# A change to a kernel

A Trainium2 kernel in raw Bass. Each change is traced through the code before it is run; then its result is given, and at the end why.

## The inputs

From the reference program:

~~~python
D_MODEL = 1024
BATCH = 1
SEQ = 256
DEPTH = 2
HEAD_DIM = 64
N_HEADS = D_MODEL // HEAD_DIM
A_HEADS = N_HEADS // 2
A_BRANCHES = ((128, 1), (512, 4), (2048, 16))
B_HEADS = N_HEADS - A_HEADS
B_Q_RANK = D_MODEL // 4
IDX_HEADS = 8
IDX_DIM = 32
TOPK_MAX = 256
C_HEADS = N_HEADS
C_KV_HEADS = C_HEADS // 8
C_WINDOW = 128
D_FF = 2816
NUM_BUCKETS = 32
MAX_DISTANCE = 2048
BLOCK = 128
EPS = 1e-6
N_EVEN = (DEPTH + 1) // 2
N_ODD = DEPTH // 2
A_W = A_HEADS * HEAD_DIM
B_W = B_HEADS * HEAD_DIM
EVEN_SIZES = (A_W, A_W, A_W, B_Q_RANK, B_W, B_W, IDX_DIM, IDX_HEADS)
EVEN_IN = sum(EVEN_SIZES)
ODD_SIZES = (C_HEADS * HEAD_DIM, C_KV_HEADS * HEAD_DIM, C_KV_HEADS * HEAD_DIM)
ODD_IN = sum(ODD_SIZES)
F32 = jnp.float32
GRID_W = 64
CTX_LEN = 256
NA_HEADS = 6
NA_WIN_R = 8
NA_WIN_C = 16
SG_GROUPS = 4
SG_CHUNK = 128
GQA_Q_HEADS = 6
GQA_KV_HEADS = 2
Q_BLOCK = 128
ROPE_THETA = 10000.0
D_A = NA_HEADS * HEAD_DIM
D_B = SG_GROUPS * HEAD_DIM
D_C = GQA_Q_HEADS * HEAD_DIM
def setup_inputs(seed=0):
    out = dict(first_inputs(seed))
    for name, value in second_inputs(seed + 1).items():
        if name != "x":
            out[name + "_2"] = value
    return out
def setup_inputs(seed=0):
    import zlib
    import numpy as np
    out = dict(_drawn_inputs(seed))
    spreads = {}
    factors = {'final_g': 2.779,
     'hyb_cq_g': 3.558,
     'swa_sinks': 4.459,
     'b_mod_2': 3.31,
     'rpb_2': 8.0,
     'b_s_2': 8.0,
     'g_sgu_2': 8.0,
     'g_q_2': 8.0,
     'g_k_2': 8.0,
     'g_out_2': 8.0}
    for name, (base, spread) in spreads.items():
        noise = np.random.default_rng([zlib.crc32(name.encode()), seed]).standard_normal(out[name].shape)
        drawn = base * np.exp(spread * noise) if base else spread * noise
        out[name] = jnp.asarray(drawn.astype(out[name].dtype))
    for name, factor in factors.items():
        out[name] = (out[name] * factor).astype(out[name].dtype)
    return out
~~~

## The kernel

This version passes the check below. Parts that the changes do not touch are left out, as marked.

~~~python
import math
from contextlib import ExitStack
import numpy as np
import concourse.bass as bass
from concourse import mybir
F32 = mybir.dt.float32
F32R = mybir.dt.float32r
ALU = mybir.AluOpType
ACT = mybir.ActivationFunctionType
AX = mybir.AxisListType
P = 128
D = 1024
KT = D // P
S = 256
FF = 2816
FB = FF // P
HD = 64
# ... lines 18 to 20 left out
NEG = -1.0e30
TAKEN = -3.0e38
TOPK = 64
UC = 384
UNIT = KT * UC
RING = 4
SPLIT = 4
# ... lines 28 to 37 left out
NVEC = _at
# ... lines 39 to 45 left out
NCONST = _at
# ... lines 47 to 88 left out
    def take(self, name, n):
        base = self.n.get(name, 0)
        self.n[name] = base + n
        return base
def tiles_cols(n):
    return -(-n // UC)
def build_program(nc, a):
    with ExitStack() as ctx:
        def sb(name, shape):
            return ctx.enter_context(nc.sbuf_tensor(name, shape, F32))
# ... lines 99 to 103 left out
        def sem(name):
            if name not in sems:
                sems[name] = ctx.enter_context(nc.semaphore(name))
            return sems[name]
        X = sb("resid", [P, KT, 2 * S])
        N = sb("normed", [P, KT, 2 * S])
        ring = [sb(f"unit{i}", [P, UNIT]) for i in range(RING)]
        SQ = sb("squares", [P, KT, S])
        RS = sb("rstd", [P, 3, S])
        BT = sb("bias", [P, 16, 256])
        vec = sb("vec", [P, NVEC])
        con = sb("con", [P, NCONST])
        WS = sb("gate_w", [P, 2, 4, P])
        BS = sb("gate_b", [P, 2, 2, P])
        MOD = sb("mod", [P, 2, 2, 48])
# ... lines 119 to 121 left out
        with ExitStack() as mixers:
            def mixer_sb(name, shape):
                return mixers.enter_context(nc.sbuf_tensor(name, shape, F32))
            SC = mixer_sb("scratch", [P, 6144])
            PJ = mixer_sb("proj", [P, 12, 2 * S])
# ... lines 127 to 130 left out
        NHI = sb_r("normed_hi", [P, KT, S])
        NLO = sb_r("normed_lo", [P, KT, S])
# ... lines 133 to 138 stand in the diff
        TB = flat[0:32, 384:400]
        ROW = flat[0:16, 512:896]
        acc = [bank(f"acc{i}") for i in range(4)]
        up = [bank(f"up{i}") for i in range(2)]
        stat = [bank(f"stat{i}") for i in range(2)]
        mean_bank = up[0]
        sum_bank = [stat[0], stat[1], up[1]]
# ... lines 146 to 148 left out
        def v(name, i):
            return vec[:, VEC[name] + i:VEC[name] + i + 1]
        ident, ones = cst("ident"), cst("ones")
        eps = small[:, 0:1]
# ... lines 153 to 155 left out
        CS = small[:, 64:80].rearrange("p (s k) -> p k s", s=2)
# ... lines 157 to 162 left out
        SEL = SC[:, 5120:5632].rearrange("p (i s) -> p i s", i=2)
        SCORE = SC[:, 5632:6144].rearrange("p (i s) -> p i s", i=2)
# ... lines 165 to 168 left out
        NAB = BT[:, 0:12, :].rearrange("p (i h) s -> p i h s", i=2)
        scratch_rows = nc.dram_tensor("bias_rows", (16, 384), F32).ap()
# ... lines 171 to 173 left out
        def at_up(u, half):
            return half if u == 0 else 3 * u - 1 + half
        def at_down(d):
            return min(4 + 3 * d, CHUNKS - 1)
        cnt = Count()
        stages = []
        loads = []
        free = []
        def add_units(name, start, n):
            loads.append((a[name], start, n))
            return cnt.take("unit", n)
        def by_tensor(n):
            base = cnt.take("unit_used", n)
            free.extend(("unit_used", base + j + 1) for j in range(n))
# ... lines 188 to 197 stand in the diff
                st["cen"] = cnt.take("cen", nb)
                st["scaled"] = cnt.take("scaled", nb)
            st["out_sem"] = "ln_out" if st["ln"] else "rms_out"
            st["out"] = cnt.take(st["out_sem"], nb)
# ... lines 202 to 215 stand in the diff
            base = add_units(*units)
            used = by_tensor(units[2])
            last = {}
            for j, job in enumerate(jobs):
                last[job["unit"]] = j
            for j, job in enumerate(jobs):
                job["slot"] = base + job["unit"]
                job["last"] = last[job["unit"]] == j
                job["done"] = ("unit_used", used + job["unit"] + 1) if job["last"] else \
                    ("proj", cnt.take("proj", 1) + 1)
                e = job["evac"]
                name = "resid" if e[0] == "resid" else {"act": "evac_act", "dve": "evac_dve"}[job["eng"]]
                job["out"] = (name, cnt.take(name, 1) + 1)
                if e[0] == "resid" and e[1] is not None:
                    job["scaled"] = cnt.take("alpha", 1) + 1
            st = dict(kind="proj", jobs=jobs, ready=ready)
            stages.append(st)
            return [(n, max(j["out"][1] for j in jobs if j["out"][0] == n)) for n in {j["out"][0] for j in jobs}]
# ... lines 234 to 243 left out
        def in_block(b, tok=0, n=S):
            return lambda b_, t=tok: X[:, b_, t:t + n]
        def xs(tok):
            return lambda b: X[:, b, tok:tok + S]
        def ns(tok):
            return lambda b: N[:, b, tok:tok + S]
        def feature_job(unit, off, m, dst, q, n=S, tok=0, src=None, kts=KT, kstep=UC):
            return dict(unit=unit, off=off, m=m, kts=kts, kstep=kstep, tm=False, n=n, dst=dst,
                        src=src or (lambda k: N[:, k, tok:tok + n]), evac=("q" if q else "copy",))
        def token_job(unit, off, n, tile, dst):
            return dict(unit=unit, off=off, m=P, kts=KT, kstep=UC, tm=True, n=n, dst=dst,
                        src=lambda k: N[:, k, tile * P:(tile + 1) * P], evac=("copy",))
        def out_jobs(toks, gain):
            jobs = []
            for b in range(KT):
# ... lines 259 to 265 stand in the diff
                kw.update(mods=mods, mod_unit=add_units("mod_units", 16 * mods, 16), mod_used=by_tensor(16),
                          mod_row=cnt.take("mod_row", 16))
# ... lines 268 to 274 left out
            return other("attn", dict(att_s=len(tiles), att_m=len(tiles), att_e=len(tiles), att_n=len(tiles),
                                      att_t=len(tiles), att_c=len(tiles), att_o=2 * len(pairs),
                                      att_out=len(pairs), att_add=len(tiles)),
                         pairs=pairs, tiles=tiles, **kw)
# ... lines 279 to 287 stand in the diff
                    jobs.append(feature_job(b // 3, (b % 3) * P, P, PJE[:, b, :], b < 4))
# ... lines 289 to 317 left out
                for j in range(8):
                    mix = j < 4
                    pairs.append(dict(q=(lambda i, j=j: PJE[:, (j if j < 4 else 8 + j), i * P:(i + 1) * P]),
                                      k=(lambda h, i, j=j: PJE[:, 4 + j, 0:(i + 1) * P]),
                                      v=(lambda h, s, j=j: VTE[:, s, (2 * j + h) * HD:(2 * j + h + 1) * HD]),
# ... lines 323 to 328 stand in the diff
                for b in range(8):
                    jobs.append(feature_job(b // 3, (b % 3) * P, P, PJE[:, b, :], True))
# ... lines 331 to 335 left out
                for j in range(8):
                    pairs.append(dict(q=(lambda i, j=j: PJE[:, j, i * P:(i + 1) * P]),
                                      k=(lambda h, i: PJE[:, 8, 0:(i + 1) * P]),
                                      v=(lambda h, s: VTE[:, s, h * HD:(h + 1) * HD]),
                                      bias=(lambda h, i, j=j: BT[:, 8 * h + j, (1 - i) * P:2 * P]),
# ... lines 341 to 352 stand in the diff
            return lambda b: MOD[:, layer, stream, which * 8 + b:which * 8 + b + 1]
        na_att = []
        for layer in range(2):
            both = layer == 0
# ... lines 357 to 392 stand in the diff
            pairs = []
# ... lines 394 to 417 left out
            done = [("att_out", at["att_out"] + len(pairs)), ("g_out", gt["g_out"] + 2 * (T // P))]
            merged = []
# ... lines 420 to 434 stand in the diff
                    c_now = q
        total_units = cnt.n["unit"]
# ... lines 437 to 439 left out
        def wait_all(eng, pairs):
            for name, value in pairs:
                eng.wait_ge(sem(name), value)
# ... lines 443 to 456 left out
        def gate_chunks(st):
            if st["T"] == 2 * S:
                return [PJ[:, b, :].rearrange("p (i t) -> p i t", i=2) for b in (6, 7)] + [
                    ZV[:, 0:2, :], ZV[:, 2:4, :]]
            return [PJ[:, 6:8, 0:S], ZV[:, 0:2, :]]
        def gate_tmp(c):
            t = SC[:, (c % 2) * 512:(c % 2 + 1) * 512]
            return t.rearrange("p (i t) -> p i t", i=2)
# ... lines 465 to 470 stand in the diff
                step = free[n][1] - free[n - RING][1]
                return all(free[n - RING + RING * t + j] == (free[n - RING][0], free[n - RING + j][1] + step * t)
# ... lines 473 to 497 left out
            sp.wait_ge(sem(x_now[0]), x_now[1])
            sp.dma_start(a["out"], X[:, :, 0:S]).then_inc(sem("store"), 16)
# ... lines 500 to 508 stand in the diff
            pool.dma_start(sinks, bass.AP(a["sinks"].tensor, 0, [[0, P], [1, 16]])).then_inc(sem("load_misc"), 16)
            pool.dma_start(WS[:, :, :, :], a["w_s"]).then_inc(sem("load_misc"), 16)
# ... lines 511 to 513 left out
                    pool.dma_start(BS[half * HD:(half + 1) * HD, layer, :, :], src).then_inc(sem("load_misc"), 16)
            pool.wait_ge(sem("rows_sb"), 1)
            pool.dma_start(scratch_rows, ROW).then_inc(sem("rows_dram"), 16)
            pool.wait_ge(sem("rows_dram"), 16)
# ... lines 518 to 523 left out
            pool.wait_ge(sem("load_con"), 32)
# ... lines 525 to 558 left out
        def _(pe):
# ... lines 560 to 567 stand in the diff
                for g, blocks in enumerate(st["groups"]):
                    for j, b in enumerate(blocks):
                        pe.wait_ge(sem("sq"), st["sq"] + n + 1)
# ... lines 571 to 573 left out
                    last.then_inc(sem("ss"), 1)
            def ffn_stage(st):
# ... lines 576 to 584 left out
                            pe.wait_ge(sem("n_split"), st["n_split"] + k + 1)
                        last = parts(up[u % 2][:, half * S:(half + 1) * S], at % SPLIT, k, NHI[:, k, :],
                                     NLO[:, k, :], k == 0 and half == 0, k == KT - 1)
                    last.then_inc(sem("chunk_used"), 1)
# ... lines 589 to 594 left out
                    last.then_inc(sem("chunk_used"), 1)
                def both(u, wait):
                    if u >= 2:
                        pe.wait_ge(sem("hidden"), wait(st["act"] + u - 1, 1))
                    ffn_up(at_up(u, 0), u, 0, wait)
                    ffn_up(at_up(u, 1), u, 1, wait)
# ... lines 601 to 606 stand in the diff
                with pe.Fori(0, trips) as i:
# ... lines 608 to 643 left out
            def attn_stage(st):
# ... lines 645 to 669 left out
                        pe.wait_ge(sem("att_out"), st["att_out"] + n - 1)
# ... lines 671 to 692 left out
                for t in range(nt + 3):
# ... lines 694 to 699 left out
                    if st["mods"] is not None and t < nt:
                        modulation(t)
            def gate_stage(st):
                T, layer = st["T"], st["layer"]
                pe.wait_ge(sem("load_misc"), 16 * 6)
                for tb in range(T // P):
                    pe.wait_ge(sem("zn"), st["zn"] + tb + 1)
                    for g in range(4):
                        h = g % 2
                        last = mm(acc[tb][h * HD:(h + 1) * HD, (g // 2) * P:(g // 2 + 1) * P],
                                  ZV[:, tb, g * HD:(g + 1) * HD], WS[:, layer, g, :], start=True, stop=True,
                                  skip_group_check=True)
                    last.then_inc(sem("g_mm"), 1)
# ... lines 713 to 723 left out
            def mod_stage(st):
                pe.wait_ge(sem("mod_read"), 16)
# ... lines 726 to 738 stand in the diff
            steps = [0]
            def link(ins):
                steps[0] += 1
                ins.then_inc(sem("act_step"), 1)
                act.wait_ge(sem("act_step"), steps[0])
            def norm_stage(st):
                wait_all(act, st["ready"])
# ... lines 746 to 751 stand in the diff
                        else:
                            src = st["src"](b)
                        fn(SQ[:, n, :], src, ACT.Square).then_inc(sem("sq"), 1)
# ... lines 755 to 758 left out
                    act.wait_ge(sem("ss"), st["ss"] + g + 1)
# ... lines 760 to 763 left out
                    fn(RS[:, g, :], RS[:, g, :], ACT.Exp, scale=-0.5).then_inc(sem("rstd"), 1)
                if st["ln"]:
                    for b in range(st["nb"]):
                        act.wait_ge(sem("scaled"), st["scaled"] + b + 1)
                        fn(st["dst"](b), st["centred"](b), ACT.Identity,
                           bias=st["shift"](b)).then_inc(sem("ln_out"), 1)
            def fixed(value, per):
                return value
            def round_chunk(st, at, u, third, wait):
# ... lines 773 to 775 left out
                    act.wait_ge(sem("chunk_used"), wait(st["chunk"] + at - SPLIT + 1, 3))
                fn(WHI[at % SPLIT][:, :], unit_slot(n)[:, third * D:(third + 1) * D], ACT.Copy).then_inc(
                    sem("w_hi"), 1)
# ... lines 779 to 795 stand in the diff
                        act.wait_ge(sem("chunk_used"), wait(st["chunk"] + at_down(d - 2) + 1, 3))
                    fn(GHI[d % 2][:, :], fG[d % 2][:, :], ACT.Copy).then_inc(sem("hidden_hi"), 1)
# ... lines 798 to 809 left out
            def proj_stage(st):
                for j, job in enumerate(st["jobs"]):
                    if job["eng"] == "act":
# ... lines 813 to 818 stand in the diff
                    act.wait_ge(sem("ix_s"), st["ix_s"] + n + 1)
# ... lines 820 to 823 left out
            def attn_stage(st):
# ... lines 825 to 861 left out
                for t in range(nt + 2):
# ... lines 863 to 865 left out
                        copies(t - 2)
# ... lines 867 to 882 stand in the diff
                    fn(LNS[:, tb, 4:5], LNS[:, tb, 3:4], ACT.Exp, scale=-0.5).then_inc(sem("zr"), 1)
            def rope_stage(st):
                for n, (b, s) in enumerate(st["items"]):
                    fn(SQ[:, n, :], PJ[:, b, s * S:(s + 1) * S], ACT.Square).then_inc(sem("r_sq"), 1)
                for n, (b, s) in enumerate(st["items"]):
                    act.wait_ge(sem("r_ss"), st["r_ss"] + n + 1)
                    link(fn(SQ[:, n, :], head_bank[n % 4][:, 0:S], ACT.Ln, bias=eps,
                            scale=1.0 / HD))
# ... lines 891 to 902 stand in the diff
        def _(dve):
            ve = nc.vector
            steps = [0]
            def link(ins):
                steps[0] += 1
                ins.then_inc(sem("dve_step"), 1)
                dve.wait_ge(sem("dve_step"), steps[0])
# ... lines 910 to 914 left out
                        ve.scalar_tensor_tensor(out=st["centred"](b), in0=mean_bank[:, 0:S], scalar=-1.0 / (st["nb"] * P),
                                                in1=st["src"](b), op0=ALU.mult, op1=ALU.add).then_inc(sem("cen"), 1)
# ... lines 917 to 920 left out
                    dve.wait_ge(sem("rstd"), st["rstd"] + g + 1)
# ... lines 922 to 924 left out
                        ve.scalar_tensor_tensor(out=dst, in0=src, scalar=st["gain"](b), in1=RS[:, g, :],
                                                op0=ALU.mult, op1=ALU.mult).then_inc(
                            sem("scaled" if st["ln"] else "rms_out"), 1)
# ... lines 928 to 930 left out
            def rest_chunk(st, at, u, third, wait, last):
                n = st["unit"] + u
                dve.wait_ge(sem("w_hi"), wait(st["hi"] + at + 1, 3))
                ve.tensor_tensor(WLO[at % SPLIT][:, :], unit_slot(n)[:, third * D:(third + 1) * D],
                                 WHI[at % SPLIT][:, :].bitcast(F32), ALU.subtract).then_inc(sem("w_split"), 1)
# ... lines 936 to 959 stand in the diff
                    ve.tensor_tensor(GLO[d % 2][:, :], g, GHI[d % 2][:, :].bitcast(F32), ALU.subtract).then_inc(
# ... lines 961 to 966 left out
                with dve.Fori(0, (FB - 6) // RING) as i:
                    def turning(value, per):
                        return i * (RING * per) + value
                    for d in range(4, 4 + RING):
# ... lines 971 to 977 stand in the diff
                    residual(x, acc[b // 2][:, (b % 2) * S:(b % 2 + 1) * S],
                             st["resid"](b) if st["resid"] else 0.5, st["resid"] is not None, st["scaled"] + b + 1)
            def residual(x, y, gain, post, value):
# ... lines 981 to 983 left out
                ve.scalar_tensor_tensor(out=x, in0=y, scalar=gain, in1=x, op0=ALU.mult, op1=ALU.add).then_inc(
                    sem("resid"), 1)
# ... lines 986 to 991 stand in the diff
                        gain = job["evac"][1]
                        residual(job["dst"], acc[j % 4][:, 0:S], 1.0 if gain is None else gain, gain is not None,
                                 job.get("scaled"))
# ... lines 995 to 1000 stand in the diff
# ... lines 1001 to 1023 left out
            def attn_stage(st):
# ... lines 1025 to 1067 left out
                    ve.tensor_copy(pairs[n]["dst"], stat[n % 2][:, 0:S]).then_inc(sem("att_out"), 1)
                nt = len(tiles)
                for t in range(nt + 5):
                    if t < nt:
                        maxima(t)
                    if 0 <= t - 1 < nt:
# ... lines 1074 to 1085 stand in the diff
                    dve.wait_ge(sem("g_e"), st["g_e"] + c + 1)
                    link(ve.tensor_scalar(t, t, 1.0, None, ALU.add))
# ... lines 1088 to 1093 stand in the diff
                    link(ve.tensor_scalar(LNS[:, tb, 1:2], LNS[:, tb, 0:1], -1.0 / 256, None, ALU.mult))
                    ve.tensor_scalar(z, z, LNS[:, tb, 1:2], None, ALU.add).then_inc(sem("zc"), 1)
                for tb in range(T // P):
# ... lines 1097 to 1102 stand in the diff
                        t = SC[:, 3072 + (2 * tb + j) * P:3072 + (2 * tb + j + 1) * P]
                        link(ve.scalar_tensor_tensor(out=t, in0=acc[tb][:, j * P:(j + 1) * P],
                                                     scalar=v("g_sgu", layer * 2 + j), in1=BS[:, layer, j, :],
                                                     op0=ALU.mult, op1=ALU.add))
                        ve.tensor_tensor(N[:, 3 + j, tb * P:(tb + 1) * P], t, PJ[:, 6 + j, tb * P:(tb + 1) * P],
                                         ALU.mult).then_inc(sem("g_out"), 1)
# ... lines 1109 to 1138 left out
            def mod_stage(st):
                dve.wait_ge(sem("mod_t"), 1)
                for layer in range(2):
# ... lines 1142 to 1146 left out
                    ve.tensor_scalar(m[:, :, 32:40], m[:, :, 32:40], 1.0, None, ALU.add).then_inc(sem("mod"), 1)
# ... lines 1148 to 1165 stand in the diff
    w = np.pad(w, ((0, 0), (0, u * UC - n)))
# ... lines 1167 to 1170 left out
    return np.concatenate([cols(w1), cols(w3), w2.reshape(FB, P, D)], axis=2)
def columns(v):
    return np.asarray(v).reshape(-1, P).T
def kernel(x, norm_g, final_g, rel_bias_table, ffn_w1, ffn_w3, ffn_w2, hyb_w_in, hyb_cq_g, hyb_wq_b, hyb_wq_idx,
# ... lines 1175 to 1178 left out
    from concourse.bass_utils import run_bass_kernel_spmd
# ... lines 1180 to 1186 stand in the diff
    cq_unit = np.zeros((1, P, UNIT), np.float32)
# ... lines 1188 to 1220 left out
~~~

## The check

Each version is built for the chip and then run in the instruction-level simulator with its race detector on. The run must end, and the outputs must be finite and agree with the reference within bounds. A version can fail by a data race, a semaphore race, a deadlock, NaN or inf, wrong values, a read of memory that it has not written, or a refusal by the build. The simulator fills memory that was never written with NaN and refuses most reads of bytes that still belong to an earlier tile.

## Change 1, to the kernel above

~~~diff
--- before.py
+++ after.py
@@ -133,6 +133,7 @@
         GHI = [sb_r(f"hidden_hi{i}", [P, S]) for i in range(2)]
         GLO = [sb_r(f"hidden_lo{i}", [P, S]) for i in range(2)]
         fE = [sb(f"silu{i}", [P, S]) for i in range(2)]
+        fA = [sb(f"scaled{i}", [P, S]) for i in range(2)]
         fG = [sb(f"hidden{i}", [P, S]) for i in range(2)]
         flat = BT[:, :, :].rearrange("p h s -> p (h s)")
         OH = flat[0:32, 0:384]
@@ -188,10 +189,10 @@
             return base
         def src_wait(*pairs):
             return list(pairs)
-        def norm(kind, groups, src, dst, gain, shift, ready, centred=None):
+        def norm(kind, groups, src, dst, gain, shift, ready, centred=None, each=None):
             nb = sum(len(g) for g in groups)
             st = dict(kind="norm", ln=kind == "ln", groups=groups, src=src, dst=dst, gain=gain, shift=shift,
-                      ready=ready, centred=centred, nb=nb, sq=cnt.take("sq", nb), ss=cnt.take("ss", len(groups)),
+                      ready=ready, each=each, centred=centred, nb=nb, sq=cnt.take("sq", nb), ss=cnt.take("ss", len(groups)),
                       rstd=cnt.take("rstd", len(groups)))
             if st["ln"]:
                 st["mean"] = cnt.take("mean", 1)
@@ -202,14 +203,26 @@
             st["rstd_free"] = cnt.n["rms_out"] - (0 if st["ln"] else nb) if "rms_out" in cnt.n else 0
             stages.append(st)
             return (st["out_sem"], st["out"] + nb)
-        def ffn(units, tok, ready, resid):
-            st = dict(kind="ffn", tok=tok, ready=ready, resid=resid, unit=add_units(*units, FB),
+        def blocks_of(r):
+            return [(r[0], r[1] - KT + b + 1) for b in range(KT)]
+        def split_early(ready):
+            st = dict(kind="early", ready=[ready])
+            stages.append(st)
+            return st
+        def ffn(units, tok, ready, resid, rms=None, each=None, ahead=None):
+            st = dict(kind="ffn", tok=tok, ready=ready, resid=resid, rms=rms, each=each, ahead=ahead, unit=add_units(*units, FB),
                       chunk=cnt.take("chunk_used", CHUNKS), hi=cnt.take("w_hi", CHUNKS),
                       split=cnt.take("w_split", CHUNKS), n_hi=cnt.take("n_hi", KT), n_split=cnt.take("n_split", KT),
                       act=cnt.take("hidden", FB), g_hi=cnt.take("hidden_hi", FB), exp=cnt.take("ffn_exp", FB), gated=cnt.take("gated", FB),
                       scaled=cnt.take("alpha", KT if resid else 0), res=cnt.take("resid", 8))
             free.extend(("w_split", st["split"] + at_down(d) + 1) for d in range(FB))
-            stages[-1]["next_ffn"] = st
+            if rms:
+                st.update(sq=cnt.take("sq", KT), ss=cnt.take("ss", 1), rstd=cnt.take("rstd", 1),
+                          scaled_a=cnt.take("scaled_a", FB))
+            if ahead:
+                ahead["ffn"] = st
+            elif not rms:
+                stages[-1]["next_ffn"] = st
             stages.append(st)
             return ("resid", st["res"] + 8)
         def proj(jobs, units, ready):
@@ -259,7 +272,7 @@
                 for t in toks:
                     jobs.append(dict(unit=b // 3, off=(b % 3) * P, m=P, kts=KT, kstep=UC, tm=False, n=S,
                                      dst=X[:, b, t:t + S], src=lambda k, t=t: N[:, k, t:t + S],
-                                     evac=("resid", gain(b, t)), eng="dve"))
+                                     evac=("resid", gain(b, t)), eng="dve", tok=t))
             return jobs
         def attention(pairs, mods=None, **kw):
             if mods is not None:
@@ -279,9 +292,11 @@
         x_ready = [("load_x", 16), ("load_con", 32)]
         for layer in range(2):
             ng = lambda j, layer=layer: (lambda b: v("norm_g", (layer * 3 + j) * 8 + b))
-            r = norm("rms", [range(KT)], xs(0), ns(0), ng(0), None, x_ready if layer == 0 else [r])
-            r = ffn(("ffn_units", (2 * layer) * FB), 0, [r], None)
-            r = norm("rms", [range(KT)], xs(0), ns(0), ng(1), None, [r])
+            if layer == 0:
+                r = ffn(("ffn_units", 0), 0, x_ready, None, rms=ng(0))
+            else:
+                r = ffn(("ffn_units", 2 * FB), 0, [], None, rms=ng(0), each=blocks_of(r))
+            r = norm("rms", [range(KT)], xs(0), ns(0), ng(1), None, [], each=blocks_of(r))
             if layer == 0:
                 jobs = []
                 for b in range(8):
@@ -323,6 +338,7 @@
                                       bias=(lambda h, i, j=j: BT[:, 2 * j + h, (1 - i) * P:2 * P]),
                                       keys=lambda i: i + 1, sel=not mix, sink=None, dst=N[:, j, 0:S]))
                 at = attention(pairs, mods=0, ready=[("top", st["top"] + 1)] + w, bias_ready=("bias0", 1))
+                early = split_early(("att_out", at["att_out"] + 8))
                 r = proj(out_jobs([0], lambda b, t: None), ("even_units", 9, 3), [("att_out", at["att_out"] + 8)])[0]
             else:
                 jobs = []
@@ -341,12 +357,13 @@
                                       keys=lambda i: i + 1, sel=False,
                                       sink=(lambda h, j=j: sinks[:, 8 * h + j:8 * h + j + 1]), dst=N[:, j, 0:S]))
                 at = attention(pairs, mods=1, ready=w, bias_ready=("bias1", 1))
+                early = split_early(("att_out", at["att_out"] + 8))
                 r = proj(out_jobs([0], lambda b, t: None), ("swa_units", 4, 3), [("att_out", at["att_out"] + 8)])[0]
             first_att = at if layer == 0 else first_att
             second_att = at
-            r = norm("rms", [range(KT)], xs(0), ns(0), ng(2), None, [r])
-            r = ffn(("ffn_units", (2 * layer + 1) * FB), 0, [r], None)
-        r = norm("rms", [range(KT)], xs(0), xs(0), lambda b: v("final_g", b), None, [r])
+            r = ffn(("ffn_units", (2 * layer + 1) * FB), 0, [], None, rms=ng(2), each=blocks_of(r), ahead=early)
+        r = norm("rms", [range(KT)], xs(0), xs(0), lambda b: v("final_g", b), None, [],
+                 each=blocks_of(r))
         other("mod", dict(mod=2, mod_t=1))
         x_now, c_now = r, ("load_ctx", 16)
         def modv(layer, which, stream):
@@ -357,36 +374,43 @@
             toks = [0, S] if both else [0]
             T = len(toks) * S
             rx = norm("ln", [range(KT)], xs(0), ns(0), modv(layer, 1, 0), modv(layer, 0, 0),
-                      [x_now, ("mod", 2)], ns(0))
-            rc = norm("ln", [range(KT)], xs(S), ns(S), modv(layer, 1, 1), modv(layer, 0, 1), [c_now], ns(S))
+                      [x_now, ("mod", 2)], ns(0), each=blocks_of(x_now))
+            rc = norm("ln", [range(KT)], xs(S), ns(S), modv(layer, 1, 1), modv(layer, 0, 1), [c_now], ns(S),
+                      each=[c_now] * KT)
             jobs = []
             def feats(unit, off, blk, q, streams):
                 n = len(streams) * S
                 tok = streams[0] * S
                 jobs.append(feature_job(unit, off, P, PJ[:, blk, tok:tok + n], q, n=n, tok=tok))
             mine, all_ = (([0, 1], [0, 1]) if both else ([0], [0, 1]))
+            for b in range(2):
+                feats(0, b * P, 6 + b, False, mine)
+            for i in range(T // P):
+                jobs.append(token_job(0, 256, 128, i, ZV[:, i, 0:128]))
+            for i in range(T // P):
+                jobs.append(token_job(1, 0, 128, i, ZV[:, i, 128:256]))
+            gate_in = len(jobs)
+            for b in range(2):
+                feats(1, (1 + b) * P, 8 + b, False, mine)
+            feats(2, 0, 10, False, mine)
+            feats(2, P, 11, False, all_)
+            for i in range(4):
+                jobs.append(token_job(2, 256, 128, i, VT[:, i, 384:512]))
             for b in range(3):
-                feats(0, b * P, b, True, mine)
+                feats(3, b * P, b, True, mine)
             for b in range(3):
-                feats(1, b * P, 3 + b, False, all_)
+                feats(4, b * P, 3 + b, False, all_)
             for i in range(4):
-                jobs.append(token_job(2, 0, 384, i, VT[:, i, 0:384]))
-            for b in range(2):
-                feats(3, b * P, 6 + b, False, mine)
-            for i in range(T // P):
-                jobs.append(token_job(3, 256, 128, i, ZV[:, i, 0:128]))
-            for i in range(T // P):
-                jobs.append(token_job(4, 0, 128, i, ZV[:, i, 128:256]))
-            for b in range(2):
-                feats(4, (1 + b) * P, 8 + b, False, mine)
-            feats(5, 0, 10, False, mine)
-            feats(5, P, 11, False, all_)
-            for i in range(4):
-                jobs.append(token_job(5, 256, 128, i, VT[:, i, 384:512]))
+                jobs.append(token_job(5, 0, 384, i, VT[:, i, 0:384]))
             w = proj(alternate(jobs), ("mix2_units", layer * 9, 6), [rx, rc])
             nchunk = T // S * 2
+            beside = stages[-1]
             gt = other("gate", dict(g_sq=nchunk, g_w=nchunk, g_e=nchunk, g_z=nchunk, zc=T // P, zr=T // P, zn=T // P,
                                     g_mm=T // P, g_out=2 * (T // P)), layer=layer, T=T, ready=w)
+            beside["gate"] = gt
+            beside["gate_in"] = [max(j["out"] for j in jobs[:gate_in] if j["out"][0] == n)
+                                 for n in ("evac_act", "evac_dve")]
+            beside["pieces"] = {gate_in + 1 + 2 * c: c for c in range(nchunk + 1)}
             items = [(8 + b, 0) for b in range(4)] + ([(8 + b, 1) for b in range(4)] if both else [(11, 1)])
             rp = other("rope", dict(r_sq=len(items), r_ss=len(items), r_rs=len(items), r_y=len(items) - 1, r_rot=4,
                                     r_out=len(items)), layer=layer, items=items, ready=w)
@@ -420,15 +444,18 @@
             for t in toks:
                 merged.append(norm("rms", [range(3), range(3, 5), range(5, 8)], ns(t), ns(t),
                                    lambda b, layer=layer: v("g_out", layer * 8 + b), None, done))
-            r = proj(out_jobs(toks, lambda b, t, layer=layer: modv(layer, 2, t // S)(b)),
-                     ("mix2_units", layer * 9 + 6, 3), merged)[0]
+            early = split_early(done[0])
+            jobs = out_jobs(toks, lambda b, t, layer=layer: modv(layer, 2, t // S)(b))
+            r = proj(jobs, ("mix2_units", layer * 9 + 6, 3), merged)[0]
             for which, t in enumerate(toks):
                 ln = lambda name, layer=layer: (lambda b: v(name, layer * 8 + b))
-                q = norm("ln", [range(KT)], xs(t), xs(t), ln("ln1_g"), ln("ln1_b"), [r], ns(t))
-                q = norm("ln", [range(KT)], xs(t), ns(t), modv(layer, 4, which), modv(layer, 3, which), [q],
-                         ns(t))
-                q = ffn(("ffn2_units", layer * FB), t, [q], modv(layer, 5, which))
-                q = norm("ln", [range(KT)], xs(t), xs(t), ln("ln2_g"), ln("ln2_b"), [q], ns(t))
+                each = [j["out"] for j in jobs if j["tok"] == t]
+                q = norm("ln", [range(KT)], xs(t), xs(t), ln("ln1_g"), ln("ln1_b"), [r], ns(t), each=each)
+                q = norm("ln", [range(KT)], xs(t), ns(t), modv(layer, 4, which), modv(layer, 3, which), [],
+                         ns(t), each=blocks_of(q))
+                q = ffn(("ffn2_units", layer * FB), t, [q], modv(layer, 5, which),
+                        ahead=early if which == 0 else None)
+                q = norm("ln", [range(KT)], xs(t), xs(t), ln("ln2_g"), ln("ln2_b"), [], ns(t), each=blocks_of(q))
                 if which == 0:
                     x_now = q
                 else:
@@ -465,6 +492,7 @@
         block = ctx.enter_context(nc.Block())
         @block.sync
         def _(sp):
+            sp.dma_start(X[:, :, 0:S], a["x"]).then_inc(sem("load_x"), 16)
             def steady(n, trips):
                 if n < RING:
                     return False
@@ -500,9 +528,6 @@
             sp.wait_ge(sem("store"), 16)
         @block.gpsimd
         def _(pool):
-            pool.dma_start(X[:, :, 0:S], a["x"]).then_inc(sem("load_x"), 16)
-            pool.dma_start(con[:, :], a["con"]).then_inc(sem("load_con"), 16)
-            pool.dma_start(vec[:, :], a["vec"]).then_inc(sem("load_con"), 16)
             pool.dma_start(OH, a["onehot"]).then_inc(sem("load_oh"), 16)
             pool.dma_start(TB, a["table"]).then_inc(sem("load_oh"), 16)
             pool.dma_start(X[:, :, S:2 * S], a["ctx"]).then_inc(sem("load_ctx"), 16)
@@ -560,8 +585,8 @@
             mm = nc.tensor.matmul
             def norm_stage(st):
                 if st["ln"]:
-                    wait_all(pe, st["ready"])
                     for j in range(st["nb"]):
+                        wait_all(pe, st["each"][j:j + 1])
                         last = mm(mean_bank[:, 0:S], ones, st["src"](j), start=j == 0, stop=j == st["nb"] - 1)
                     last.then_inc(sem("mean"), 1)
                 n = 0
@@ -601,6 +626,11 @@
                 def fixed(value, per):
                     return value
                 both(0, fixed)
+                if st["rms"]:
+                    for b in range(KT):
+                        pe.wait_ge(sem("sq"), st["sq"] + b + 1)
+                        last = mm(sum_bank[0][:, 0:S], ones, SQ[:, b, :], start=b == 0, stop=b == KT - 1)
+                    last.then_inc(sem("ss"), 1)
                 both(1, fixed)
                 ffn_down(at_down(0), 0, True, fixed)
                 trips = (FB - 2) // RING
@@ -726,13 +756,17 @@
                 for n in range(4):
                     last = nc.tensor.transpose(acc[0][:, n * 48:(n + 1) * 48], MROW[:, n, :], ident[0:48, 0:48])
                 last.then_inc(sem("mod_t"), 1)
-            pe.wait_ge(sem("load_oh"), 32)
-            mm(stat[1][0:16, 0:384], TB, OH, start=True, stop=True).then_inc(sem("rows"), 1)
-            pe.wait_ge(sem("rows_sb"), 1)
+            def early_stage(st):
+                pass
+            def bias_rows():
+                pe.wait_ge(sem("load_oh"), 32)
+                mm(stat[1][0:16, 0:384], TB, OH, start=True, stop=True).then_inc(sem("rows"), 1)
             run = dict(norm=norm_stage, ffn=ffn_stage, proj=proj_stage, index=index_stage, attn=attn_stage,
-                       gate=gate_stage, rope=rope_stage, mod=mod_stage)
-            for st in stages:
+                       gate=gate_stage, rope=rope_stage, mod=mod_stage, early=early_stage)
+            for n, st in enumerate(stages):
                 run[st["kind"]](st)
+                if n == 0:
+                    bias_rows()
         @block.scalar
         def _(act):
             fn = nc.scalar.activation
@@ -746,6 +780,8 @@
                 n = 0
                 for g, blocks in enumerate(st["groups"]):
                     for b in blocks:
+                        if st["each"] and not st["ln"]:
+                            wait_all(act, st["each"][n:n + 1])
                         if st["ln"]:
                             act.wait_ge(sem("cen"), st["cen"] + n + 1)
                             src = st["centred"](b)
@@ -779,17 +815,43 @@
             def ffn_ahead(st):
                 round_chunk(st, 0, 0, 0, fixed)
                 round_chunk(st, 1, 0, 1, fixed)
+            def early_stage(st):
+                wait_all(act, st["ready"])
+                ffn_ahead(st["ffn"])
             def ffn_stage(st):
-                for k in range(KT):
-                    act.wait_ge(sem(st["ready"][0][0]), st["ready"][0][1] - KT + k + 1)
-                    fn(NHI[:, k, :], N[:, k, st["tok"]:st["tok"] + S], ACT.Copy).then_inc(sem("n_hi"), 1)
+                tok = st["tok"]
+                if st["rms"]:
+                    wait_all(act, st["ready"])
+                    if st["each"]:
+                        wait_all(act, st["each"][0:1])
+                    if not st["ahead"]:
+                        ffn_ahead(st)
+                    for k in range(KT):
+                        if st["each"]:
+                            wait_all(act, st["each"][k:k + 1])
+                        fn(NHI[:, k, :], X[:, k, tok:tok + S], ACT.Identity, scale=st["rms"](k)).then_inc(
+                            sem("n_hi"), 1)
+                    for k in range(KT):
+                        fn(SQ[:, k, :], X[:, k, tok:tok + S], ACT.Square).then_inc(sem("sq"), 1)
+                else:
+                    for k in range(KT):
+                        act.wait_ge(sem(st["ready"][0][0]), st["ready"][0][1] - KT + k + 1)
+                        fn(NHI[:, k, :], N[:, k, tok:tok + S], ACT.Copy).then_inc(sem("n_hi"), 1)
                 round_chunk(st, at_up(1, 0), 1, 0, fixed)
                 round_chunk(st, at_up(1, 1), 1, 1, fixed)
+                if st["rms"]:
+                    act.wait_ge(sem("ss"), st["ss"] + 1)
+                    link(fn(RS[:, 0, :], sum_bank[0][:, 0:S], ACT.Ln, bias=eps, scale=1.0 / D))
+                    fn(RS[:, 0, :], RS[:, 0, :], ACT.Exp, scale=-0.5).then_inc(sem("rstd"), 1)
                 def hidden(d, ahead, wait):
                     act.wait_ge(sem("chunk_used"), wait(st["chunk"] + at_up(d, 1) + 1, 3))
                     if d >= 2:
                         act.wait_ge(sem("gated"), wait(st["gated"] + d - 1, 1))
-                    fn(fE[d % 2][:, :], up[d % 2][:, 0:S], ACT.Exp, scale=-1.0).then_inc(sem("ffn_exp"), 1)
+                    a_ = up[d % 2][:, 0:S]
+                    if st["rms"]:
+                        act.wait_ge(sem("scaled_a"), wait(st["scaled_a"] + d + 1, 1))
+                        a_ = fA[d % 2][:, :]
+                    fn(fE[d % 2][:, :], a_, ACT.Exp, scale=-1.0).then_inc(sem("ffn_exp"), 1)
                     round_chunk(st, at_down(d), d, 2, wait)
                     act.wait_ge(sem("hidden"), wait(st["act"] + d + 1, 1))
                     if d >= 2:
@@ -813,6 +875,8 @@
                         act.wait_ge(sem(job["done"][0]), job["done"][1])
                         evacuate(act, j, job, lambda d, s, f: fn(d, s, ACT.Copy, scale=f)).then_inc(
                             sem("evac_act"), 1)
+                    if j in st.get("pieces", ()):
+                        gate_piece(st, st["pieces"][j])
             def index_stage(st):
                 for n in range(16):
                     i = n // 8
@@ -867,16 +931,20 @@
                     if st["mods"] is not None and t % 2 == 0 and t >= 2:
                         modulation(t // 2 - 1)
             def gate_stage(st):
-                T = st["T"]
-                wait_all(act, st["ready"])
+                pass
+            def gate_piece(proj_st, c):
+                st = proj_st["gate"]
                 chunks = gate_chunks(st)
-                for c, z in enumerate(chunks):
+                if c == 0:
+                    wait_all(act, proj_st["gate_in"])
+                if c < len(chunks):
                     if c >= 2:
                         act.wait_ge(sem("g_z"), st["g_z"] + c - 1)
-                    fn(gate_tmp(c), z, ACT.Square).then_inc(sem("g_sq"), 1)
+                    fn(gate_tmp(c), chunks[c], ACT.Square).then_inc(sem("g_sq"), 1)
                     act.wait_ge(sem("g_w"), st["g_w"] + c + 1)
                     fn(gate_tmp(c), gate_tmp(c), ACT.Exp, scale=-GELU_C).then_inc(sem("g_e"), 1)
-                for tb in range(T // P):
+                    return
+                for tb in range(st["T"] // P):
                     act.wait_ge(sem("zc"), st["zc"] + tb + 1)
                     link(fn(SC[:, 2048 + tb * 256:2304 + tb * 256], ZV[:, tb, :], ACT.Square, accum_out=LNS[:, tb, 2:3]))
                     link(fn(LNS[:, tb, 3:4], LNS[:, tb, 2:3], ACT.Ln, bias=eps, scale=1.0 / 256))
@@ -891,12 +959,14 @@
                     fn(SQ[:, n, :], SQ[:, n, :], ACT.Exp, scale=-0.5).then_inc(sem("r_rs"), 1)
             def mod_stage(st):
                 pass
+            act.dma_start(vec[:, :], a["vec"]).then_inc(sem("load_con"), 16)
+            act.dma_start(con[:, :], a["con"]).then_inc(sem("load_con"), 16)
             nc.scalar.preload_act_table_set("natural_log_exp_and_others")
             act.wait_ge(sem("setup"), 1)
             act.wait_ge(sem("load_con"), 32)
             fn(CTMP, vec[:, VEC["cond"]:VEC["cond"] + 16], ACT.Exp, scale=-1.0).then_inc(sem("cond_exp"), 1)
             run = dict(norm=norm_stage, ffn=ffn_stage, proj=proj_stage, index=index_stage, attn=attn_stage,
-                       gate=gate_stage, rope=rope_stage, mod=mod_stage)
+                       gate=gate_stage, rope=rope_stage, mod=mod_stage, early=early_stage)
             for st in stages:
                 run[st["kind"]](st)
         @block.vector
@@ -936,24 +1006,45 @@
             def ffn_ahead(st):
                 rest_chunk(st, 0, 0, 0, fixed, False)
                 rest_chunk(st, 1, 0, 1, fixed, False)
+            def early_stage(st):
+                ffn_ahead(st["ffn"])
             def ffn_stage(st):
                 tok = st["tok"]
+                if st["rms"] and not st["ahead"]:
+                    ffn_ahead(st)
                 for k in range(KT):
                     dve.wait_ge(sem("n_hi"), st["n_hi"] + k + 1)
-                    ve.tensor_tensor(NLO[:, k, :], N[:, k, tok:tok + S], NHI[:, k, :].bitcast(F32),
-                                     ALU.subtract).then_inc(sem("n_split"), 1)
+                    if st["rms"]:
+                        ve.scalar_tensor_tensor(out=NLO[:, k, :], in0=X[:, k, tok:tok + S], scalar=st["rms"](k),
+                                                in1=NHI[:, k, :].bitcast(F32), op0=ALU.mult,
+                                                op1=ALU.subtract).then_inc(sem("n_split"), 1)
+                    else:
+                        ve.tensor_tensor(NLO[:, k, :], N[:, k, tok:tok + S], NHI[:, k, :].bitcast(F32),
+                                         ALU.subtract).then_inc(sem("n_split"), 1)
                 rest_chunk(st, at_up(1, 0), 1, 0, fixed, False)
                 rest_chunk(st, at_up(1, 1), 1, 1, fixed, False)
                 base = steps[0]
+                ns_ = 4 if st["rms"] else 3
+                if st["rms"]:
+                    dve.wait_ge(sem("rstd"), st["rstd"] + 1)
                 def hidden(d, ahead, wait):
                     e, g, u = fE[d % 2][:, :], fG[d % 2][:, :], up[d % 2]
+                    a_ = u[:, 0:S]
+                    if st["rms"]:
+                        dve.wait_ge(sem("chunk_used"), wait(st["chunk"] + at_up(d, 1) + 1, 3))
+                        a_ = fA[d % 2][:, :]
+                        ve.tensor_tensor(a_, u[:, 0:S], RS[:, 0, :], ALU.mult).then_inc(sem("scaled_a"), 1)
                     dve.wait_ge(sem("ffn_exp"), wait(st["exp"] + d + 1, 1))
-                    ve.tensor_scalar(e, e, 1.0, None, ALU.add).then_inc(sem("dve_step"), 1)
-                    dve.wait_ge(sem("dve_step"), wait(base + 3 * d + 1, 3))
-                    ve.reciprocal(e, e).then_inc(sem("dve_step"), 1)
-                    dve.wait_ge(sem("dve_step"), wait(base + 3 * d + 2, 3))
-                    ve.tensor_tensor(e, e, u[:, 0:S], ALU.mult).then_inc(sem("dve_step"), 1)
-                    dve.wait_ge(sem("dve_step"), wait(base + 3 * d + 3, 3))
+                    step = [0]
+                    def next_step(ins):
+                        step[0] += 1
+                        ins.then_inc(sem("dve_step"), 1)
+                        dve.wait_ge(sem("dve_step"), wait(base + ns_ * d + step[0], ns_))
+                    next_step(ve.tensor_scalar(e, e, 1.0, None, ALU.add))
+                    next_step(ve.reciprocal(e, e))
+                    next_step(ve.tensor_tensor(e, e, a_, ALU.mult))
+                    if st["rms"]:
+                        next_step(ve.tensor_tensor(e, e, RS[:, 0, :], ALU.mult))
                     ve.tensor_tensor(g, e, u[:, S:2 * S], ALU.mult).then_inc(sem("hidden"), 1)
                     rest_chunk(st, at_down(d), d, 2, wait, True)
                     dve.wait_ge(sem("hidden_hi"), wait(st["g_hi"] + d + 1, 1))
@@ -971,7 +1062,7 @@
                         hidden(d, True, turning)
                 for d in (FB - 2, FB - 1):
                     hidden(d, False, fixed)
-                steps[0] += 3 * FB
+                steps[0] += ns_ * FB
                 dve.wait_ge(sem("chunk_used"), st["chunk"] + CHUNKS)
                 for b in range(KT):
                     x = X[:, b, tok:tok + S]
@@ -986,6 +1077,8 @@
             def proj_stage(st):
                 for j, job in enumerate(st["jobs"]):
                     if job["eng"] != "dve":
+                        if j in st.get("pieces", ()):
+                            gate_piece(st, st["pieces"][j])
                         continue
                     dve.wait_ge(sem(job["done"][0]), job["done"][1])
                     if job["evac"][0] == "resid":
@@ -995,6 +1088,8 @@
                     else:
                         evacuate(dve, j, job, lambda d, s, f: ve.tensor_scalar(d, s, f, None, ALU.mult)).then_inc(
                             sem("evac_dve"), 1)
+                    if j in st.get("pieces", ()):
+                        gate_piece(st, st["pieces"][j])
             def index_stage(st):
                 wait_all(dve, st["ready"])
                 for i in range(2):
@@ -1074,12 +1169,14 @@
                         scale(t - 1)
                     if t >= 8 and t % 4 == 0 and t // 4 - 2 < len(pairs):
                         outputs(t // 4 - 2)
-            def gate_stage(st):
-                T, layer = st["T"], st["layer"]
-                wait_all(dve, st["ready"])
-                dve.wait_ge(sem("load_misc"), 16 * 6)
-                for c, z in enumerate(gate_chunks(st)):
-                    t = gate_tmp(c)
+            def gate_piece(proj_st, c):
+                st = proj_st["gate"]
+                T = st["T"]
+                chunks = gate_chunks(st)
+                if c == 0:
+                    wait_all(dve, proj_st["gate_in"])
+                if c < len(chunks):
+                    z, t = chunks[c], gate_tmp(c)
                     dve.wait_ge(sem("g_sq"), st["g_sq"] + c + 1)
                     link(ve.tensor_scalar(t, t, 0.044715, 1.0, ALU.mult, ALU.add))
                     ve.tensor_tensor(t, t, z, ALU.mult).then_inc(sem("g_w"), 1)
@@ -1088,6 +1185,7 @@
                     link(ve.reciprocal(t, t))
                     ve.tensor_tensor(z, z, t, ALU.mult).then_inc(sem("g_z"), 1)
                     dve.wait_ge(sem("g_z"), st["g_z"] + c + 1)
+                    return
                 for tb in range(T // P):
                     z = ZV[:, tb, :]
                     link(ve.tensor_reduce(LNS[:, tb, 0:1], z, AX.X, ALU.add))
@@ -1097,6 +1195,10 @@
                     dve.wait_ge(sem("zr"), st["zr"] + tb + 1)
                     ve.tensor_scalar(ZV[:, tb, :], ZV[:, tb, :], LNS[:, tb, 4:5], None, ALU.mult).then_inc(
                         sem("zn"), 1)
+            def gate_stage(st):
+                T, layer = st["T"], st["layer"]
+                wait_all(dve, st["ready"])
+                dve.wait_ge(sem("load_misc"), 16 * 6)
                 for tb in range(T // P):
                     dve.wait_ge(sem("g_mm"), st["g_mm"] + tb + 1)
                     for j in range(2):
@@ -1148,18 +1250,20 @@
             ve.memset(eps, EPS).then_inc(sem("setup"), 1)
             dve.wait_ge(sem("load_con"), 32)
             ve.tensor_scalar(GQ, vec[:, VEC["g_q"]:VEC["g_q"] + 2], QSCALE, None, ALU.mult)
+            def bias_rows():
+                dve.wait_ge(sem("rows"), 1)
+                ve.tensor_copy(ROW, stat[1][0:16, 0:384]).then_inc(sem("rows_sb"), 1)
             dve.wait_ge(sem("cond_exp"), 1)
             link(ve.tensor_scalar(CTMP, CTMP, 1.0, None, ALU.add))
             link(ve.reciprocal(CTMP, CTMP))
             ve.tensor_tensor(small[:, 64:80], CTMP, vec[:, VEC["cond"]:VEC["cond"] + 16], ALU.mult).then_inc(
                 sem("cond"), 1)
-            dve.wait_ge(sem("rows"), 1)
-            ve.tensor_copy(ROW, stat[1][0:16, 0:384]).then_inc(sem("rows_sb"), 1)
-            dve.wait_ge(sem("rows_dram"), 16)
             run = dict(norm=norm_stage, ffn=ffn_stage, proj=proj_stage, index=index_stage, attn=attn_stage,
-                       gate=gate_stage, rope=rope_stage, mod=mod_stage)
-            for st in stages:
+                       gate=gate_stage, rope=rope_stage, mod=mod_stage, early=early_stage)
+            for n, st in enumerate(stages):
                 run[st["kind"]](st)
+                if n == 0:
+                    bias_rows()
 def column_units(w):
     n = w.shape[1]
     u = tiles_cols(n)
@@ -1180,7 +1284,7 @@
     swa_cols = np.concatenate([np.r_[j * HD:(j + 1) * HD, (8 + j) * HD:(9 + j) * HD] for j in range(8)])
     gqa_cols = np.concatenate([np.r_[j * HD:(j + 1) * HD, (3 + j) * HD:(4 + j) * HD] for j in range(3)])
     swa_in = np.concatenate([swa_w_in[0][:, swa_cols], swa_w_in[0][:, 1024:]], axis=1)
-    in2_cols = np.r_[0:1664, 1664 + gqa_cols, 2048:2304]
+    in2_cols = np.r_[1152:1664, 1664 + gqa_cols, 2048:2304, 0:1152]
     out2_rows = np.r_[0:640, 640 + gqa_cols]
     def feature_major(t):
         return t[0].T.reshape(KT, P, S).transpose(1, 0, 2)
~~~

### Trace

**Step 1. Hunks in order.**
- `fA`: two new [P, S] fp32 tiles, 2 KiB per partition.
- `norm` gains `each`. New `blocks_of` and `split_early`. `ffn` gains `rms`, `each`, `ahead`, and counts on `sq`, `ss`, `rstd`, `scaled_a`.
- `out_jobs` adds `tok`.
- Norms 0 and 2 are folded into the ffns. `early` stages are placed before the out projections.
- The mixer projection is reordered to put gate columns first. `gate_in` and `pieces` are added, and `in2_cols` is permuted.
- LN norms take `each`.
- `x` moves to the SP queue, `vec` and `con` to the ACT queue.
- PE: per-block waits in LN, a sum of squares into `sum_bank[0]` inside ffn, `bias_rows` after stage 0, and no wait on `rows_sb`.
- ACT: `early_stage`, rms ffn, `gate_piece` inside `proj_stage`.
- DVE: the same, with `ns_` steps per hidden block, `gate_stage` cut down, and the `rows_dram` wait removed.

**Step 2. Loads and bias rows.** `load_con` still gets 16+16 and is waited at 32; `load_x` gets 16. ACT waits for both through `x_ready` before any read in stage 0. PE's use of `ones` follows `sq`, so it follows ACT's wait. In `bias_rows` PE writes `stat[1]` after the first ffn, which uses `up`, `acc` and `stat[0]`. DVE copies it, and pool waits `rows_sb`. DVE's next `rms_out` increments come after that copy in its strict FIFO, and the projection consumes them. No printed part of stage 0 waits on pool, so no cycle shows. With the `rows_dram` wait gone from DVE, ROW's only shown reader is pool's DMA, and pool itself waits `rows_dram`.

**Step 3. Is the rms ffn ordered and correct?** ACT writes `NHI` as X·gain with `scale=st["rms"](k)`, a [P,1] operand, which ACTIVATE accepts. DVE writes X·gain − NHI after `n_hi`. PE runs `both(0)`, waits `sq`, and increments `ss`. ACT rounds chunks 2 and 3, which are below SPLIT, then waits `ss`, so there is no cycle.

Hidden d=0: DVE waits `chunk_used` base+2 and writes `fA[0]`. ACT waits `scaled_a` base+1 and makes Exp. DVE waits `ffn_exp`, then runs four steps at base+1 to base+4. At d=4 the fixed value is base+16+step, and the loop adds 16 per trip, matching four blocks of four steps. Trips are (22−6)/4 = 4, covering 4..19, and then 20 and 21; `steps` advances by 88. DVE's overwrite of `fA[0]` at d=2 follows ACT's `ffn_exp` for d=0. The result is a·sigmoid(a)·rstd·u with a already scaled by rstd, which is the right algebra.

**Step 4. Does layer 1's first ffn overrun the previous ffn?** There is no norm between them now. `blocks_of(r)[0]` is the first `resid` of the earlier ffn, and DVE makes that one after `dve.wait_ge(sem("chunk_used"), st["chunk"] + CHUNKS)`. PE is therefore finished with WHI, WLO and NHI, and DVE is finished with RS. Closed by that wait.

**Step 5. Early splits.** After `att_out`, ACT splits ffn unit 0, which is three units past the out projection's first. With a ring of four it needs the unit before the out projection freed. That one belongs to the preceding attention or projection, which PE has already issued. DVE's half waits `w_hi`. The location of WHI is in omitted lines, but its earlier PE readers precede this point.

**Step 6. LN with `each`.** PE now starts the mean per block. The second LN of a pair has `ready=[]`; PE waits all eight `ln_out` values, so `mean` orders DVE's write of N after ACT's last read of it. `MOD` is covered for ACT by `ready` and for DVE by `rstd`.

**Step 7. Column permutation.** New columns: 1152..1663 (512), gqa 384, then 256, ending at 1152 = 3·384; then q, k, v fill units 3, 4 and 5. Unit 0 gives blocks 6, 7 and z columns 0:128; unit 1 gives z 128:256 and blocks 8, 9; unit 2 gives 10, 11 and v. This agrees with the jobs.

**Step 8. Gate pieces: can ACT and DVE lock?** Layer 0 has T=512: `gate_in` = 2+4+4 = 10, and jobs total 28. `pieces` = {11:0, 13:1, 15:2, 17:3, 19:4}. Both engines run the piece at the same j, whichever owns the job (DVE also in its `continue` branch). Piece 0 waits only for evacuations of jobs 0..9, all issued earlier. The g_sq, g_w, g_e, g_z handshake stays inside a piece. No cycle.

**Step 9. What does `zn` order now?** Before the change DVE's gate code began with `wait_all(dve, st["ready"])`, with `ready=w` meaning every projection evacuation. So `zn` also told PE that all `acc` banks had been read. Now `zn` is incremented in piece 4, right after job 19. The `ready` wait stays in DVE's `gate_stage`, which follows `zn`.

PE's gate stage is unchanged and fully printed: it waits `load_misc`, then `pe.wait_ge(sem("zn"), st["zn"] + tb + 1)`, then writes `acc[tb]` with `start=True`. Evacuation uses `acc[j % 4]` (as `residual` shows), so jobs 24, 25, 26, 27 sit in acc[0], acc[1], acc[2], acc[3]. They are the 384-wide VT token jobs.

Is there any wait that orders those evacuations before the gate matmuls? The gate stage directly follows the projection in `stages`. `zn` covers evacuations only around job 19. PE's reuse rule inside the projection lies in the omitted lines; four banks in rotation need only job j−4, so issuing job 27 covers job 23. Nothing printed covers 24 to 27. An extra drain at the end of PE's `proj_stage` would be needed, and none is visible.

**Step 10. Effect.** On acc[3], PE issues job 27, then four groups of small gate matmuls. Job 27's reader starts only when its semaphore arrives and streams 384 columns out of the bank. PE can write the bank during, or before, that read. The Trainium skill's PSUM page says a TensorE write and a VectorE or ScalarE read on one bank and quadrant are not arbitrated: they collide and the read returns wrong data. Layer 1 has the same gap: 24 jobs, the last four in acc[0..3], and the gate writes acc[0] and acc[1], jobs 20 and 21's banks.

**Step 11. Space.** The ffn set listed after `mixers` gains 2 KiB. `fG` may now overlay ZV's start instead of VT's end; its last readers come before `resid`, which the next stage awaits. The total cannot be formed from the printed lines.

**Step 12. Weighing.** The rms ffn, early splits, LN waits and pieces close. The gate matmuls into `acc` after an early `zn` do not: the order once carried by `ready` was lost when the producer moved. The forecast is a data race on PSUM, reported before wrong values matter. The remaining doubt is an unseen drain in PE's `proj_stage`.

Verdict before the run: it fails with a data race (chance of passing: 17 in 100).

### Result

The version failed with a data race.

~~~text
PsumBankConflict: PSUM bank conflict (core 0): PE WRITE(acc0) and the earlier Activation READ(acc0) both use PSUM bank 0, partitions 0-31, and nothing orders them: the earlier instruction is Activation instruction #850 and engine PE is only synchronized with Activation instructions through #849.
Prior Instruction I-9479 : ACT Activation wait:S[proj]>=64 out=[dt.float32@values_set:[[2048, 128], [1, 384]]] in=[dt.float32@acc0_set:[[512, 128], [1, 384]], 0, 1, 0] func=ActivationFunctionType.Copy  update:S[evac_act]++1
Current Instruction I-4614 :  PE Matmult wait:S[zn]>=1 out=[dt.float32@acc0_set:[[512, 64], [1, 128]]] in=[dt.float32@gate_w_set:[[1024, 128], [1, 128]], dt.float32@gate_v_set:[[1024, 128], [1, 64]]] start_tensor_calc=True stop_tensor_calc=True tile_size=(128, 64) tile_position=(0, 0) 
~~~

## Trying a fix

Step 9 found it. PE Matmult I-4614, holding only `zn` at 1, writes `acc0` while Activation I-9479, after `proj` 64, reads 384 columns there; PE knows Activation through #849, not #850. The moved `zn` no longer carries `ready`, so PE's gate must wait for it.

~~~diff
--- before.py
+++ after.py
@@ -732,4 +732,5 @@
             def gate_stage(st):
                 T, layer = st["T"], st["layer"]
+                wait_all(pe, st["ready"])
                 pe.wait_ge(sem("load_misc"), 16 * 6)
                 for tb in range(T // P):
~~~

`ready` holds the projection's last `evac_act` and `evac_dve` counts, so every `acc` bank is read before a gate matmul. Those evacuations need only projection matmuls already issued, and the pieces wait on nothing later from PE, so no cycle opens. No count or tile changes. ACT's rope squares need blocks 8 to 11, which `zc` and the piece's links cover. A hidden second fault in the overlay or early splits remains possible. Chance of passing: 77 in 100.

The patched version passed the check.

The run confirms that PE's wait on `ready` closes the race and that the check found nothing further; the patched version was not run on a chip. It is a cure. It gives up overlap of gate matmuls with the projection's last evacuations, while `gate_piece` on ACT and DVE stays inside the projection. The forecast's cover for the rope squares assumes that the left-out `alternate` keeps job order.

## Why change 1 failed

The rule is that accesses by two engines to one PSUM bank in the same 32-partition quadrant must be ordered. The Trainium skill's PSUM page supports it: a TensorE write against a ScalarE or VectorE read there is not arbitrated, raises `PSUM_COLLISION` and corrupts the read. Before the change, DVE's `wait_all(dve, st["ready"])` ahead of all gate arithmetic protected these lines. On a chip the result could be wrong whenever the gate matmul writes the bank during or before that evacuation's read (not run).

The trace in hindsight. The trace's forecast of a data race was right. Step 9 decided it, by asking what `zn` still orders. Step 8 is false at "handshake stays inside a piece": for `c >= 2` ACT waits `st["g_z"] + c - 1`, which an earlier piece supplies; its finding of no cycle stands. Step 9's "An extra drain at the end of PE's `proj_stage` would be needed" is wrong as a remedy: a drain of PE waits for PE's own work, not for the evacuations on ACT and DVE; the patched version puts `wait_all(pe, st["ready"])` at the start of PE's `gate_stage` instead. The message settles the doubt about an unseen drain. Step 5 on WHI, step 9 on PE's reuse rule and step 11 on overlays rest on left-out lines.

To carry over. When a producer is moved earlier so that work overlaps, list everything its semaphore ordered implicitly, and check each consumer that relied on it, above all PE writing PSUM banks whose last evacuations the moved signal no longer covers.
